# A change to a kernel

A Trainium2 kernel in Tile. Each change is traced through the code before it is run; then its result is given, and at the end why.

## The inputs

From the reference program:

~~~python
D_MODEL = 1024
BATCH = 1
SEQ = 1024
DEPTH = 1
N_MIXERS = 2
N_A_LAYERS = (DEPTH + N_MIXERS - 1) // N_MIXERS
N_B_LAYERS = DEPTH // N_MIXERS
A_HEADS = D_MODEL // 128
A_HEAD_DIM = 128
A_V_DIM = 128
Q_RANK = 256
KV_RANK = 256
IDX_HEADS = 8
IDX_DIM = 64
TOPK_MAX = 256
Q_BLOCK = 128
A_IN = Q_RANK + KV_RANK + IDX_DIM + IDX_HEADS
NUM_BUCKETS = 32
MAX_DISTANCE = 128
G_HEADS = 4
G_KD = D_MODEL // 2
G_VD = D_MODEL
G_DK = G_KD // G_HEADS
G_DV = G_VD // G_HEADS
G_RANK = 16
GATE_TAU = 16.0
CHUNK = 64
B_IN = 2 * G_KD + 2 * G_VD + G_RANK
D_FF = 2816
CONV_WIDTH = 3
EPS = 1e-6
kernel_name = "hybrid_dsa_gla_convffn"
_drawn_inputs = setup_inputs
def setup_inputs(seed: int = 0) -> dict:
    key = jax.random.key(seed)
    ks = iter(jax.random.split(key, 40))
    f32 = jnp.float32
    def w(shape, fan_in):
        return jax.random.normal(next(ks), shape, f32) * fan_in ** -0.5
    def gain(shape):
        return 1.0 + 0.05 * jax.random.normal(next(ks), shape, f32)
    def small(shape, s=0.02):
        return s * jax.random.normal(next(ks), shape, f32)
    nA, nB = N_A_LAYERS, N_B_LAYERS
    return {
        "x": jax.random.normal(next(ks), (BATCH, SEQ, D_MODEL), f32),
        "c": jax.random.normal(next(ks), (BATCH, D_MODEL), f32),
        "rel_bias": small((NUM_BUCKETS, A_HEADS), 0.2),
        "a_w_in": w((nA, D_MODEL, A_IN), D_MODEL),
        "a_g_cq": gain((nA, Q_RANK)),
        "a_g_ckv": gain((nA, KV_RANK)),
        "a_w_uq": w((nA, Q_RANK, A_HEADS * A_HEAD_DIM), Q_RANK),
        "a_w_uk": w((nA, A_HEADS, A_HEAD_DIM, KV_RANK), A_HEAD_DIM),
        "a_w_uv": w((nA, A_HEADS, KV_RANK, A_V_DIM), KV_RANK),
        "a_w_qi": w((nA, Q_RANK, IDX_HEADS * IDX_DIM), Q_RANK),
        "a_w_o": w((nA, A_HEADS * A_V_DIM, D_MODEL), A_HEADS * A_V_DIM),
        "b_w_in": w((nB, D_MODEL, B_IN), D_MODEL),
        "b_w_g2": w((nB, G_RANK, G_KD), G_RANK),
        "b_b_g": small((nB, G_KD)),
        "b_g_norm": gain((nB, G_VD)),
        "b_w_o": w((nB, G_VD, D_MODEL), G_VD),
        "ada_w": w((DEPTH, D_MODEL, 6 * D_MODEL), D_MODEL),
        "ada_b": small((DEPTH, 6 * D_MODEL)),
        "g_mix": gain((DEPTH, D_MODEL)),
        "g_ffn": gain((DEPTH, D_MODEL)),
        "f_w_in": w((DEPTH, D_MODEL, 2 * D_FF), D_MODEL),
        "f_conv_w": w((DEPTH, CONV_WIDTH, D_FF), CONV_WIDTH),
        "f_conv_b": small((DEPTH, D_FF)),
        "f_w_out": w((DEPTH, D_FF, D_MODEL), D_FF),
        "g_final": gain((D_MODEL,)),
    }
def setup_inputs(seed=0):
    import zlib
    import numpy as np
    out = dict(_drawn_inputs(seed))
    spreads = {}
    factors = {'rel_bias': 4.442, 'a_g_cq': 4.461, 'a_g_ckv': 3.092, 'g_mix': 3.35, 'f_conv_b': 6.658}
    for name, (base, spread) in spreads.items():
        noise = np.random.default_rng([zlib.crc32(name.encode()), seed]).standard_normal(out[name].shape)
        drawn = base * np.exp(spread * noise) if base else spread * noise
        out[name] = __import__('jax').numpy.asarray(drawn.astype(out[name].dtype))
    for name, factor in factors.items():
        out[name] = (out[name] * factor).astype(out[name].dtype)
    return out
~~~

## The kernel

This version passes the check below. Parts that the changes do not touch are left out, as marked.

~~~python
import heapq
import math
from contextlib import ExitStack
import numpy as np
import concourse.bass as bass
import concourse.tile as tile
from concourse import mybir
F = mybir.dt.float32
R = mybir.dt.float32r
U = mybir.dt.uint32
BF = mybir.dt.bfloat16
AF = mybir.ActivationFunctionType
OP = mybir.AluOpType
T, D, P = 1024, 1024, 128
NT, KD = T // P, D // P
H, HD, RANK = 8, 128, 256
IH, ID = 8, 64
A_IN = 584
NSEL = 256
DFF = 2816
NF = DFF // P
EPS = 1e-6
MASKED = -1.0e30
NEAR = 2 * P
NSLOT = 35
PASSES = 5
FILL_A = 5
FILL_1 = (8, 14, 22, 24, 31)
FILL_2 = (0, 3, 4, 6, 8, 8, 12)
SPLIT = 6
WARM = (57, 5, 2, 13)
LAGS = ((0, 0), (1, 2), (2, 4), (3, 5))
STEPS_D = (0, 2, 4, 6, 9, 10, 13, 14, 16, 18)
# ... lines 34 to 41 stand in the diff
WO_AT = (31, 35, 38, 41, 44, 46, 48, 50)
I32 = mybir.dt.int32
LATER = (2.5, 1.0, 2.5)
LEAD = 2
D_LAG = 5
DEFER = 0
XE = 'QQQQQQQD'
NCOPY = 8
COLN = 1
COLS = {"s0": (0, 1, 0, 256), "s1": (2, 1, 256, 256), "s2": (4, 1, 512, 512), "h0": (8, 0, 0, 512),
        "h1": (12, 0, 512, 512)}
FOLD = 'DDDPDPPP'
SH_POOL = (2, 3, 5, 7)
CUT_3 = 6
CUT_4 = 4
CUT_7 = 2
FREE = "AGD"
NW = 'PDDDPPDD'
W2B_DVE = {(6, 1), (4, 1), (5, 1), (6, 0)}
# ... lines 61 to 68 stand in the diff
    in_order = set("PADG")
    class Engine:
        def __init__(self, engine, name):
            self.engine, self.name = engine, name
        def __getattr__(self, op):
            f = getattr(self.engine, op)
            if not callable(f):
                return f
            def issue(*args, **kw):
                r = f(*args, **kw)
                if self.name in in_order:
                    tc.keep_in_program_order(r)
                return r
            return issue
    pe, act, dve, pool = [Engine(e, n) for e, n in zip((nc.tensor, nc.scalar, nc.vector, nc.gpsimd), "PADG")]
    const = ctx.enter_context(tc.tile_pool(name="const", bufs=1))
    big_pool = ctx.enter_context(tc.tile_pool(name="big", bufs=2))
    slots = ctx.enter_context(tc.tile_pool(name="slots", bufs=NSLOT))
    dram = ctx.enter_context(tc.tile_pool(name="dram", bufs=1, space=bass.MemoryType.DRAM))
    psum_ctx = ctx.enter_context(ExitStack())
    psum = psum_ctx.enter_context(tc.tile_pool(name="psum", bufs=4, space=bass.MemoryType.PSUM))
    def big(shape, dt, name):
        return big_pool.tile(shape, dt, name=name, tag="big")
    def slot(shape, dt, name):
        return slots.tile(shape, dt, name=name, tag="slot")
    def bank2(name):
        return psum.tile([P, 1024], F, name=name, tag="ps")
    def bank1(name):
        return bank2(name)[:, :512]
    def col(n, name, dt=F):
        return const.tile([P, n], dt, name=name)
    def cyc(n, name, bufs, dt=F):
        return const.tile([P, n], dt, name=name, tag=name, bufs=bufs)
    def split(dst_h, dst_l, src, low):
        act.copy(dst_h, src)
        low.tensor_tensor(dst_l, src, dst_h.bitcast(F), op=OP.subtract)
# ... lines 105 to 108 left out
    def pipelined(units, order):
        depth = max(lag for _, lag in order)
# ... lines 111 to 142 left out
    def ada_load(m, k):
        w = slot([P, 1024], F, f"ada{m}_{k}")
        nc.sync.dma_start(w, a["ada_w"][k * P:(k + 1) * P, m * D:(m + 1) * D])
# ... lines 146 to 151 left out
    def ada_cols(acc, m, name, ks=range(KD)):
        n = len(ks)
        ps = bank1("adac") if n * COLN <= 512 else bank2("adac")
        for i, k in enumerate(ks):
# ... lines 156 to 159 left out
    def ada_row(acc, m, name, halves=None):
        row = slot([P, 1024], F, name)
        nc.sync.dma_start(row, bass.AP(tensor=a["ada_b"].tensor, offset=a["ada_b"].offset + m * D,
                                       ap=[[0, P], [1, D]]))
        ps = halves or [bank2("adar").rearrange("p (n c) -> p n c", n=2)[:, j] for j in range(2)]
        for j in range(2):
            js = slice(j * 512, (j + 1) * 512)
            pe.matmul(ps[j], ones, acc[:, js], start=True, stop=True)
            dve.tensor_tensor(row[:, js], ps[j], row[:, js], op=OP.add)
        return row
    ada = {}
    def ada_piece(m, k):
        if k == 0:
            ada[m] = slot([P, 1024], F, f"acc{m}")
        ada_step(ada[m], ada_load(m, k), k)
    def rstd(ss, n, width, name):
        t = cyc(width, name, 4)
        dve.tensor_scalar(t, ss, 1.0 / n, EPS, op0=OP.mult, op1=OP.add)
        r = cyc(width, name + "r", 4)
        pool.tensor_tensor(r, t, mhalf.to_broadcast([P, width]), op=OP.pow)
        return r
    def bc(cols):
        return cols[:, :, None].to_broadcast([P, cols.shape[-1], P])
    def norm(src, e="D"):
        ss = cyc(1, "ss", 4)
        xn = slot([P, 1024], F, "xn")
        act.activation(xn, src, AF.Square, accum_out=ss)
        rs = rstd(ss, D, 1, "rx")
        if e == "A":
            act.activation(xn, src, AF.Copy, scale=rs)
        else:
            {"D": dve, "P": pool}[e].tensor_scalar(xn, src, rs, None, op0=OP.mult)
# ... lines 192 to 196 left out
    def load_xt(t):
        xts[t] = slot([P, KD, P], F, f"xt{t}")
        nc.sync.dma_start(xts[t], a["xt"][t])
    def split_x(t):
        hts[t] = slot([P, KD, P], R, "h_h"), slot([P, KD, P], R, "h_l")
        h, lo = hts[t]
        if XE[t] == "P":
            pool.tensor_copy(h, xts[t])
            pool.tensor_tensor(lo, xts[t], h.bitcast(F), op=OP.subtract)
        else:
            split(h, lo, xts[t], {"D": dve, "Q": pool}[XE[t]])
    def stats(t):
        ss = cyc(1, "ss", 4)
        act.activation(x_in[t], x_in[t], AF.Square, accum_out=ss)
        m = cyc(1, "rx", 4)
        dve.tensor_scalar(m, ss, 1.0 / D, EPS, op0=OP.mult, op1=OP.add)
        rms[t] = cyc(1, "rxx", 8)
        pool.tensor_tensor(rms[t], m, mhalf, op=OP.pow)
    blocks = {}
    def block_load(name):
        i0, m, c0, w = COLS[name]
        ws = []
        for i in range(w // P):
            ws.append(slot([P, D // w, w], F, f"ad{name}{i}"))
            nc.sync.dma_start(ws[-1], a["ada_c"][i0 + i].rearrange("p (b w) -> p b w", w=w))
        blocks[name] = [ws, slot([P, w], F, f"ac{name}"), None]
    def block_acc(name, ks=range(KD)):
        ws, acc, _ = blocks[name]
# ... lines 225 to 227 left out
    def block_cols(name):
        _, m, c0, w = COLS[name]
        acc = blocks[name][1]
        n, k0 = w // P, c0 // P
        ps = bank1("adac")
# ... lines 233 to 240 left out
    win = [slot([P, A_IN], F, f"win{k}") for k in range(KD)]
# ... lines 242 to 256 left out
    win_h = big([P, KD, A_IN], R, "win_h")
    win_l = big([P, KD, A_IN], R, "win_l")
    a_ms = {}
    def fold_cols(name):
        _, _, c0, w = COLS[name]
# ... lines 262 to 267 left out
    def fold(*ks):
        for k in ks:
            if FOLD[k] == "D":
                act.activation(win_h[:, k], win[k], AF.Copy, scale=a_ms[k])
                dve.scalar_tensor_tensor(win_l[:, k], win[k], a_ms[k], win_h[:, k].bitcast(F),
                                         op0=OP.mult, op1=OP.subtract)
            else:
                w = slot([P, A_IN], F, "wins")
                act.activation(w, win[k], AF.Copy, scale=a_ms[k])
# ... lines 277 to 279 left out
    def shift_part(name):
        k0 = COLS[name][2] // P
        sh_m = block_cols(name)
        for i in range(COLS[name][3] // P):
            k = k0 + i
            if k in SH_POOL:
# ... lines 286 to 288 left out
                act.activation(w, win[k], AF.Copy, scale=sh_m[:, i:i + 1])
                if w is not part_p:
                    pool.tensor_tensor(part_p, part_p, w, op=OP.add)
            elif k == 0:
# ... lines 293 to 296 left out
    def shift_row():
        ps = bank2("shr")
# ... lines 299 to 301 left out
        act.copy(sh_row[:, 0:256], ps[:, 0:256])
        act.copy(sh_row[:, 256:584], ps[:, 512:840])
# ... lines 304 to 306 left out
    w_abs = mis(NT * IH).rearrange("p (t h) -> p t h", t=NT)
    w_sgn = mis(NT * IH).rearrange("p (t h) -> p t h", t=NT)
    c_w = (IH ** -0.5) * (ID ** -0.5)
    ps_a, cn_a = {}, {}
    def a_mm(t, ks=range(KD)):
# ... lines 312 to 314 left out
        ps = ps_a[t]
        if len(ks) == 2:
            for i in range(3):
                for k in ks:
                    lhs, rhs = (h_l if i == 1 else h_h), (win_l if i == 2 else win_h)
                    for o0, c0, n in ((0, 0, 256), (512, 256, 328)):
                        pe.matmul(ps[:, o0:o0 + n], lhs[:, k], rhs[:, k, c0:c0 + n],
                                  start=k == 0 and i == 0, stop=k == KD - 1 and i == 2)
            return
        for k in ks:
            for o0, c0, n in ((0, 0, 256), (512, 256, 328)):
                three(ps[:, o0:o0 + n], h_h[:, k], h_l[:, k], win_h[:, k, c0:c0 + n], win_l[:, k, c0:c0 + n],
                      k == 0, k == KD - 1)
    raws = {}
    def a_raw(t):
        ps = ps_a[t]
        raws[t] = raw = slot([P, A_IN], F, "raw")
        if t < NCOPY:
            act.copy(raw[:, 0:256], ps[:, 0:256])
            act.copy(raw[:, 256:584], ps[:, 512:840])
        else:
            for c, o in ((slice(0, 256), 0), (slice(256, 584), 256)):
                dve.scalar_tensor_tensor(raw[:, c], ps[:, c.start + o:c.stop + o], rms[t], sh_row[:, c],
                                         op0=OP.mult, op1=OP.add)
    def a_norm(t):
        raw = raws[t]
        ss = cyc(2, "ss2", 4)
        cn_a[t] = cn = slot([P, 640], F, "cn")
        if t < NCOPY:
            dve.scalar_tensor_tensor(raw, raw, rms[t], sh_row, op0=OP.mult, op1=OP.add)
        act.activation(cn[:, 0:256], raw[:, 0:256], AF.Square, accum_out=ss[:, 0:1])
        act.activation(cn[:, 256:512], raw[:, 256:512], AF.Square, accum_out=ss[:, 1:2])
        rs = rstd(ss, RANK, 2, "rc")
        act.copy(cn[:, 512:640].rearrange("p (r j) -> p r j", r=2),
                 raw[:, None, 512:576].to_broadcast([P, 2, ID]))
        dve.tensor_scalar(cn[:, 0:256], raw[:, 0:256], rs[:, 0:1], None, op0=OP.mult)
        dve.tensor_scalar(cn[:, 256:512], raw[:, 256:512], rs[:, 1:2], None, op0=OP.mult)
        wi = cyc(IH, "wi", 2)
        dve.tensor_scalar(wi, raw[:, 576:584], c_w, None, op0=OP.mult)
# ... lines 354 to 356 left out
    def a_ct(t):
        cn = cn_a[t]
        hf, o = divmod(t, 4)
        if o == 0:
            for d, nm in ((cq_h, "cqh"), (cq_l, "cql"), (ck_h, "ckh"), (ck_l, "ckl")):
                d[hf] = slot([P, 2, 512], R, f"{nm}{hf}")
# ... lines 363 to 365 left out
        cs = slot([P, 4, P], F, "cs")
        for j, g in ((0, gcq), (2, gckv)):
            dve.tensor_tensor(cs[:, j:j + 2], pt[:, j * P:(j + 2) * P].rearrange("p (k t) -> p k t", k=2),
                              bc(g), op=OP.mult)
        sl = slice(o * P, (o + 1) * P)
        split(cq_h[hf][:, :, sl], cq_l[hf][:, :, sl], cs[:, 0:2], dve)
        split(ck_h[hf][:, :, sl], ck_l[hf][:, :, sl], cs[:, 2:4], dve)
        ts = slice(t * P, (t + 1) * P)
        act.copy(ki_h[:, ts], pt[:, 512:640])
        dve.tensor_tensor(ki_l[:, ts], pt[:, 512:640], ki_h[:, ts].bitcast(F), op=OP.subtract)
    def load_w2(src, c0, name):
        w = slot([P, 2, 512], F, name)
        nc.sync.dma_start(w, src.rearrange("(k p) n -> p k n", p=P)[:, :, c0:c0 + 512])
# ... lines 379 to 387 left out
    def warm(n):
        ps = bank1("warm")
        for _ in range(n):
# ... lines 391 to 485 left out
    vv = big([P, NT, H * HD], F, "vv")
    wq_h, wq_l = wq
    def unit_kq(name, g, h, dst, ch, cl, scale):
        wh, wl = w_now[name, g]
        for hf in range(2):
# ... lines 491 to 495 left out
            if scale:
                act.activation(half_t, ps, AF.Copy, scale=scale)
            else:
                act.copy(half_t, ps)
    def unit_v(g, t):
        wh, wl = w_now["w_uv", g]
        for u in (t, t + 1):
            ps = bank1("vp")
            hf, o = divmod(u, 4)
            for k in range(2):
                sl = slice(o * P, (o + 1) * P)
                three(ps, ck_h[hf][:, k, sl], ck_l[hf][:, k, sl], wh[:, k], wl[:, k], k == 0, k == 1)
            act.copy(vv[:, u, g * 512:(g + 1) * 512], ps)
    qt = {}
    fill = []
    for t0 in (0, 4):
        for g in range(2):
            for t in (t0, t0 + 2):
                fill.append((("w_uv", g), lambda g=g, t=t: unit_v(g, t)))
    for g in range(2):
        for h in range(4):
            fill.append((("w_ukt", g), lambda g=g, h=h: unit_kq("w_ukt", g, h, kt[:, 4 * g + h], ck_h, ck_l, None)))
    for g in range(2):
        for h in range(4):
            fill.append((("w_uq", g), lambda g=g, h=h: unit_kq("w_uq", g, h, qt[4 * g + h], cq_h, cq_l, HD ** -0.5)))
    keys = [("w_uv", 0), ("w_uv", 1), ("w_ukt", 0), ("w_ukt", 1), ("w_uq", 0), ("w_uq", 1)]
    def run_fill():
# ... lines 523 to 525 left out
        if all(k != key for k, _ in fill) and i + 3 < len(keys):
            prep(keys[i + 3])
    qi = [slot([P, 1024], R, f"qi{h}") for h in range(IH)]
    def q_idx(hf):
        t0 = 256 if hf == 0 else 0
        for j in range(4):
            ps = bank1("qi")
            ta, tb = qi[2 * j], qi[2 * j + 1]
# ... lines 534 to 537 left out
            v = slice(hf * 512 + t0, hf * 512 + 512)
            act.copy(ta[0:64, v], o[0:64])
            act.copy(tb[64:128, v], o[64:128])
            dve.tensor_tensor(ta[64:128, v], o[0:64], ta[0:64, v].bitcast(F), op=OP.subtract)
            dve.tensor_tensor(tb[0:64, v], o[64:128], tb[64:128, v].bitcast(F), op=OP.subtract)
# ... lines 543 to 546 left out
    ps = bank1("rb")
    pe.matmul(ps[0:H, 0:384], relb, oneh, start=True, stop=True)
    line = slot([H, 384], F, "line")
    act.copy(line, ps[0:H, 0:384])
    skew = dram.tile([H, P, 384], F, name="skew")
    nc.sync.dma_start(skew, line[:, None, :].to_broadcast([H, P, 384]))
# ... lines 553 to 569 left out
    def b_unit(t, h):
# ... lines 571 to 573 left out
        ps = bank2("ix")
# ... lines 575 to 580 left out
        act.activation(rl[:, :n], ps[:, :n], AF.Relu, scale=w_abs[:, t, h:h + 1])
# ... lines 582 to 589 left out
    def exact(tiles, thr):
# ... lines 591 to 598 left out
        def count(op, lim):
            for i, t in enumerate(tiles):
# ... lines 601 to 614 left out
        for i, t in enumerate(tiles):
# ... lines 616 to 624 left out
    def topk(tiles, passes):
        m = len(tiles)
        small_end.append(misc_end[0])
# ... lines 628 to 631 left out
        for i, t in enumerate(tiles):
# ... lines 633 to 637 left out
        pool.tensor_tensor(sd, sd, half.to_broadcast([P, m]), op=OP.pow)
# ... lines 639 to 654 left out
        junks = [mis(256, mybir.dt.uint8) for _ in range(2)]
        def count(out, share=False):
            if share:
                dve.tensor_scalar(nthr, thr, -1.0, None, op0=OP.mult)
                for i, t in enumerate(tiles):
# ... lines 660 to 664 left out
            for i, t in enumerate(tiles):
# ... lines 666 to 670 left out
            if share:
                for i, t in enumerate(tiles):
# ... lines 673 to 675 left out
        def wide(mask):
            return mask[:, None, :].to_broadcast([P, 2, m])
        for it in range(passes):
# ... lines 679 to 683 left out
            if it + 1 < passes:
                dve.tensor_tensor(t1, lo[:, 1], hi[:, 1], op=OP.subtract)
                dve.reciprocal(t1, t1)
                dve.tensor_tensor(t2, hi[:, 0], lo[:, 0], op=OP.subtract)
# ... lines 688 to 706 left out
        for i, t in enumerate(tiles):
            n = (t + 1) * P
            pen = slot([P, 1024], F, "pen")
            act.activation(pen[:, :n], score[t][:, :n], AF.Relu, scale=steep[:, i:i + 1], bias=t2[:, i:i + 1])
            dve.scalar_tensor_tensor(pen[:, :n], score[t][:, :n], sg[:, i:i + 1], pen[:, :n],
                                     op0=OP.mult, op1=OP.subtract)
# ... lines 713 to 732 left out
        for i, t in enumerate(tiles):
# ... lines 734 to 741 left out
    def load_near():
        for i in range(2):
            near.append(slot([P, 4, NEAR], F, f"near{i}"))
            nc.sync.dma_start(near[i], bass.AP(tensor=skew.tensor, offset=skew.offset + 4 * i * P * 384 + 127,
                                               ap=[[383, P], [P * 384, 4], [1, NEAR]]))
    def make_mn(t, i):
        mns[t, i] = mn = slot([P, 4, NEAR], F, "mn")
        nb = near[i]
        if t < 2:
# ... lines 751 to 753 left out
            pool.tensor_tensor(mn[:, :, j0:j0 + P], nb[:, :, P:], tri[:, None, :].to_broadcast([P, 4, P]), op=OP.add)
        else:
            n = (t + 1) * P
            pool.tensor_tensor(mn, nb, score[t][:, None, n - NEAR:n].to_broadcast([P, 4, NEAR]), op=OP.add)
    def small_d(h):
        st = {}
        at = ((0, 0, P), (1, P, 2 * P))
        def qk():
# ... lines 762 to 765 left out
            mx = cyc(2, "mx", 4)
            st["rs"] = rs = cyc(4, "rsm", 4)
            for t, c0, n in at:
                dve.tensor_tensor_reduce(out=lg[:, c0:c0 + n], in0=ps[:, c0:c0 + n],
                                         in1=mns[t, h // 4][:, h % 4, :n], scale=-1.0,
                                         scalar=3.0e38, op0=OP.add, op1=OP.min, accum_out=mx[:, t:t + 1])
            for t, c0, n in at:
                act.activation(lg[:, c0:c0 + n], lg[:, c0:c0 + n], AF.Exp, bias=mx[:, t:t + 1], scale=-1.0,
                               accum_out=rs[:, t:t + 1])
# ... lines 775 to 777 left out
        def tr():
            for k in range(3):
                pe.transpose(st["ps"][:, 512 + k * P:512 + (k + 1) * P], st["lg"][:, k * P:(k + 1) * P], ident)
            act.copy(st["lg"][:, 512:896], st["ps"][:, 512:896])
            dve.reciprocal(st["rs"][:, 2:4], st["rs"][:, 0:2])
        def pv():
            for t, c0, n in at:
# ... lines 785 to 788 left out
                act.activation(o_sb[t][:, h], po, AF.Copy, scale=st["rs"][:, 2 + t:3 + t])
        return qk, tr, pv
    def interleave(work, gen, steps, first=0):
        done = 0
        for i, f in enumerate(work):
            f()
            while gen is not None and done < (i + 1 - first) * steps / (len(work) - first):
                done += 1
# ... lines 797 to 799 left out
    def drain(gen):
        if gen is not None:
            for _ in gen:
# ... lines 803 to 806 left out
    def with_fills(work, at):
        out = []
        for i, f in enumerate(work):
# ... lines 810 to 830 left out
    def stages_d(t, h):
# ... lines 832 to 835 left out
        def qk():
# ... lines 837 to 843 left out
            mx = cyc(2, "mx", 4)
            dve.tensor_tensor_reduce(out=lg[:, far:n], in0=pl[:, far:n], in1=mn[:, :nn], scale=-1.0, scalar=3.0e38,
                                     op0=OP.add, op1=OP.min, accum_out=mx[:, 0:1])
            m = mx[:, 0:1]
            if far:
                dve.tensor_tensor_reduce(out=lg[:, :far], in0=pl[:, :far], in1=score[t][:, :far], scale=-1.0,
                                         scalar=mx[:, 0:1], op0=OP.add, op1=OP.min, accum_out=mx[:, 1:2])
                m = mx[:, 1:2]
            if h == 0:
                rsum_t[t] = cyc(H, "rsum", 4)
            act.activation(lg[:, :n], lg[:, :n], AF.Exp, bias=m, scale=-1.0, accum_out=rsum_t[t][:, h:h + 1])
        def tr():
# ... lines 856 to 860 left out
            act.copy(st["p"][:, :n], pt[:, :n])
# ... lines 862 to 864 left out
            po = po_t[t, h // 4][:, h % 4 * HD:(h % 4 + 1) * HD]
            for k in range(t + 1):
                pe.matmul(po, st["p"][:, k * P:(k + 1) * P], vv[:, k, h * HD:(h + 1) * HD],
                          start=k == 0, stop=k == t)
        def fin():
            if h == 0:
                o_sb[t] = slot([P, H, HD], F, f"o{t}")
            if h % 4 == 3:
                h4 = slice(h - 3, h + 1)
                rinv = cyc(4, "rinv", 4)
                dve.reciprocal(rinv, rsum_t[t][:, h4])
                dve.tensor_tensor(o_sb[t][:, h4], po_t[t, h // 4].rearrange("p (h v) -> p h v", h=4),
                                  rinv[:, :, None].to_broadcast([P, 4, HD]), op=OP.mult)
        return [qk, tr, pv, fin]
    units = [stages_d(t, h) for t in range(2, NT) for h in range(H)]
    wo = []
    def prep_wo(gt_m):
        k = len(wo)
        w = slot([P, 1024], F, f"wo{k}")
        nc.sync.dma_start(w, a["w_o"][k * P:(k + 1) * P, :])
        pool.tensor_tensor(w, w, gt_m, op=OP.mult)
        wh = slot([P, 1024], R, f"woh{k}")
        wl = slot([P, 1024], R, f"wol{k}")
        split(wh, wl, w, pool)
        wo.append((wh, wl))
    side = {}
    def at(r, f):
        side.setdefault(r, []).append(f)
# ... lines 893 to 899 stand in the diff
        at(r, lambda: prep_wo(ada["gt_m"]))
    for t in range(NT):
        for i in range(2):
            if t >= 2:
                at(max(0, 8 * (t - 2) + 4 * i - 6), lambda t=t, i=i: make_mn(t, i))
    search = topk(tuple(range(SPLIT, NT)), PASSES)
    for r in range(len(units) + LAGS[-1][1]):
        if search is not None and r in STEPS_D:
            for _ in range(STEPS_D.count(r)):
                next(search, 0)
        if r == max(STEPS_D) + 1:
            drain(search)
            search = None
        for f in side.get(r, []):
            f()
        for s, lag in LAGS:
            if 0 <= r - lag < len(units):
                units[r - lag][s]()
    a_f = col(8, "a_f")
    dve.scalar_tensor_tensor(a_f, ada["sc_f"], 1.0, gffn, op0=OP.add, op1=OP.mult)
    ada["a_f"] = a_f
    sh_f = ada["sh_f"]
    x1d = [dram.tile([P, D], F, name=f"x1d{t}") for t in range(NT)]
    x_r = {}
    hm = {}
    ost, xn1 = {}, {}
    def load_xr(t):
        x_r[t] = slot([P, 1024], F, f"xr{t}")
        nc.sync.dma_start(x_r[t], a["x"][t * P:(t + 1) * P, :])
    def w0(t):
        if t == 0:
            load_xr(0)
        if t + 1 < NT:
            load_xr(t + 1)
        pt = bank2("ot")
        for k in range(KD):
            pe.transpose(pt[:, k * P:(k + 1) * P], o_sb[t][:, k], ident)
        o_h = slot([P, KD, P], R, "o_h")
        o_l = slot([P, KD, P], R, "o_l")
        ost[t] = o_h, o_l
        split(o_h, o_l, pt.rearrange("p (k t) -> p k t", k=KD), dve)
    def w1(t):
        o_h, o_l = ost[t]
        ps = bank2("wo")
        for j in range(2):
            js = slice(j * 512, (j + 1) * 512)
            for k in range(KD):
                three(ps[:, js], o_h[:, k], o_l[:, k], wo[k][0][:, js], wo[k][1][:, js], k == 0, k == KD - 1)
        x1 = x_r[t]
        dve.tensor_tensor(x1, ps, x1, op=OP.add)
# ... lines 950 to 952 left out
    def comb_big(names):
        t = big([P, 4, 4, 512], R, "comb")
        for i, nm in enumerate(names):
            h, l = t[:, 2 * i], t[:, 2 * i + 1]
            comb[nm] = (lambda k, h=h: h[:, k]), (lambda k, l=l: l[:, k]), h, l
    def w2a(t, halves):
        hf, o = divmod(t, 4)
        hm[t] = g = slot([P, KD, P], F, f"hm{t}")
        for k in range(KD):
            pe.transpose(halves[k // 4][:, k % 4], xn1[t][:, k * P:(k + 1) * P], ident)
        if t in HM_ACT:
            for k in range(KD):
                act.activation(g[:, k], halves[k // 4][:, k % 4], AF.Identity, bias=sh_f[:, k:k + 1], scale=a_f[:, k:k + 1])
        else:
            for i in range(2):
                ks = slice(4 * i, 4 * i + 4)
                dve.tensor_tensor(g[:, ks], halves[i], bc(ada["a_f"][:, ks]), op=OP.mult)
            dve.tensor_tensor(g, g, bc(sh_f), op=OP.add)
    def w2b(t):
# ... lines 972 to 974 left out
        sl = slice(o * P, (o + 1) * P)
        base = g[:, 4 * hf:4 * hf + 4]
        ph, plo = comb[plain][2][:, :, sl], comb[plain][3][:, :, sl]
        act.copy(ph, base)
        oh, olo = comb[other][2][:, :, sl], comb[other][3][:, :, sl]
        diff = slot([P, 4, P], F, "diff")
        dve.tensor_tensor(diff, g[:, 4 - 4 * hf:8 - 4 * hf], base, op=OP.subtract)
        act.copy(oh, diff)
        e0, e1 = [dve if (t, i) in W2B_DVE else pool for i in range(2)]
        e0.tensor_tensor(plo, base, ph.bitcast(F), op=OP.subtract)
        e1.tensor_tensor(olo, diff, oh.bitcast(F), op=OP.subtract)
    raw, pair = {}, {}
    def load_up(c, j):
        raw[c, j] = w = slot([P, 2, 4, P], F, f"fw{c}_{j}")
# ... lines 989 to 991 left out
    prods = [
# ... lines 993 to 997 left out
        (blk(0, 1), blk(1, 1), OP.subtract, "s7"),
        (blk(1, 0), blk(0, 0), OP.subtract, "s6"),
    ]
    wsum, nsum = {}, [0]
    def prep_sum(c, i):
        b0, b1, op, _ = prods[i]
        pair[c, i] = None
        if b1 is None:
            wsum[c, i] = raw[c, b0[0]][:, b0[1]]
        else:
            wsum[c, i] = ring[:, nsum[0] % 2]
            nsum[0] += 1
            pool.tensor_tensor(wsum[c, i], raw[c, b0[0]][:, b0[1]], raw[c, b1[0]][:, b1[1]], op=op)
    def prep_split(c, i):
        if (c, i) not in pair:
            prep_sum(c, i)
        pair[c, i] = w = slot([P, 2, 4, P], R, f"pr{c}_{i}")
        split(w[:, 0], w[:, 1], wsum[c, i], dve if (i in UP_LOW_DVE[c >= NF - 2]) else pool)
    ut, vt, st, bank_of = {}, {}, {}, {}
    def bank(name):
        return banks.tile([P, 512], F, name=name, tag="bk")
    def product(c, i):
        bank_of[c, i] = ps = bank(f"m{i}")
# ... lines 1021 to 1024 left out
    lo_t, hi_t = slice(0, 512), slice(512, 1024)
    def after(c, i):
        m = bank_of.get((c, i))
        if i == 1:
            vt[c] = slot([P, T], F, "v")
            act.copy(vt[c][:, hi_t], m)
            dve.tensor_tensor(vt[c][:, lo_t], bank_of[c, 0], vt[c][:, hi_t], op=OP.add)
        elif i == 2:
            ut[c] = slot([P, T], F, "u")
            act.copy(ut[c][:, lo_t], m)
        elif i == 3:
            u, v = ut[c], vt[c]
            dve.tensor_tensor(u[:, hi_t], m, u[:, lo_t], op=OP.add)
            dve.tensor_tensor(u[:, lo_t], u[:, lo_t], bank_of[c, 0], op=OP.subtract)
            dve.tensor_tensor(v[:, hi_t], v[:, hi_t], m, op=OP.subtract)
        elif i == 4:
            dve.tensor_tensor(ut[c][:, lo_t], m, ut[c][:, lo_t], op=OP.subtract)
            dve.tensor_tensor(vt[c][:, hi_t], m, vt[c][:, hi_t], op=OP.subtract)
        elif i == 5:
            u = ut[c]
            dve.tensor_tensor(u[:, lo_t], m, u[:, lo_t], op=OP.add)
            cw = [convw[:, j * NF + c:j * NF + c + 1] for j in range(3)]
            st[c] = s = slot([P, T], F, "conv")
            act.activation(s, u, AF.Identity, bias=convb[:, c:c + 1], scale=cw[2])
            def taps():
                dve.scalar_tensor_tensor(s[:, 1:], u[:, :T - 1], cw[1], s[:, 1:], op0=OP.mult, op1=OP.add)
                dve.scalar_tensor_tensor(s[:, 2:], u[:, :T - 2], cw[0], s[:, 2:], op0=OP.mult, op1=OP.add)
                act.activation(s, s, AF.Gelu)
            later(LATER[0], taps)
        elif i == 6:
            v = vt[c]
            dve.tensor_tensor(v[:, hi_t], m, v[:, hi_t], op=OP.add)
            def gate():
                s = st[c]
                dve.tensor_tensor(s, s, v, op=OP.mult)
                q = c // 2
                if c % 2 == 0:
                    nc.sync.dma_start(ga[1, q // 2][q % 2], s[:, lo_t])
                else:
                    nc.sync.dma_start(ga[2, q // 2][q % 2], s[:, lo_t])
                    nc.sync.dma_start(ga[4, q // 2][q % 2], s[:, hi_t])
                    later(LATER[1], lambda: a_sums(q))
            later(LATER[1], gate)
    NP = NF // 2
    ND = (NP + 1) // 2
    ga = {(i, d): dram.tile([2, P, 512], F, name=f"ga{i}_{d}") for i in range(1, 8) for d in range(ND)}
    def a_sums(q):
        g0, g1 = st[2 * q], st[2 * q + 1]
        sa, sb = slot([P, 2, 512], F, "sa"), slot([P, 2, 512], F, "sb")
        for o, x, y, op, i in ((sa[:, 0], g0[:, hi_t], g1[:, hi_t], OP.add, 5), (sa[:, 1], sa[:, 0], g0[:, lo_t], OP.subtract, 6),
                               (sb[:, 0], g0[:, lo_t], g0[:, hi_t], OP.subtract, 7),
# ... lines 1076 to 1081 stand in the diff
        heapq.heappush(events, (clock[0] + dt, serial[0], f))
    def on_pe(dur, f):
        while events and events[0][0] <= clock[0]:
            heapq.heappop(events)[2]()
        f()
        clock[0] += dur
    comb_big(("b11", "s4"))
    comb_big(("b22", "s3"))
    for r in range(NT):
        w0(r)
        if r == NT - 2:
            load_up(0, 1)
        if r == NT - 1:
            ring = slot([P, 2, 4, P], F, "ring")
            prep_split(0, 0)
            prep_sum(0, 1)
            prep_split(0, 1)
        if r >= 1:
            w1(r - 1)
# ... lines 1101 to 1106 stand in the diff
    def two_banks():
        return [bank("xt").rearrange("p (k t) -> p k t", k=4) for _ in range(2)]
    sums = {}
    terms = {"s1": (0, 4), "s7": (4, 4), "s6": (0, 0)}
    def sum_tile(nm, o):
        if o == 0:
            sums[nm] = [slot([P, 2, 512], F, f"{nm}s{i}") for i in range(2)]
        sl = slice(o * P, (o + 1) * P)
        x, y = terms[nm]
        for i in range(2):
            dve.tensor_tensor(sums[nm][i][:, :, sl], hm[o][:, x + 2 * i:x + 2 * i + 2],
                              hm[4 + o][:, y + 2 * i:y + 2 * i + 2], op=OP.add)
    def sum_split(nm):
        h, lo = [], []
        for i in range(2):
            h.append(slot([P, 2, 512], R, f"{nm}h{i}"))
            lo.append(slot([P, 2, 512], R, f"{nm}l{i}"))
            act.copy(h[i], sums[nm][i])
            dve.tensor_tensor(lo[i], sums[nm][i], h[i].bitcast(F), op=OP.subtract)
        comb[nm] = (lambda k: h[k // 2][:, k % 2]), (lambda k: lo[k // 2][:, k % 2])
    load_up(1, 1)
    w2a(NT - 2, two_banks())
    product(0, 0)
    load_up(0, 0)
    prep_sum(1, 1)
    prep_split(1, 0)
    w2b(NT - 2)
    prep_split(1, 1)
    prep_sum(0, 2)
    for nm in ("s1", "s7"):
        for o in range(2):
            sum_tile(nm, o)
    product(0, 1)
    w2a(NT - 1, two_banks())
    product(1, 0)
    after(0, 1)
    w2b(NT - 1)
    prep_split(0, 2)
    prep_split(0, 3)
    prep_sum(0, 4)
    for nm in ("s1", "s7"):
        for o in range(2, 4):
            sum_tile(nm, o)
    product(1, 1)
    sum_split("s1")
    after(1, 1)
    prep_split(0, 4)
    prep_sum(0, 5)
    for o in range(4):
        sum_tile("s6", o)
    sum_split("s7")
    prep_split(0, 5)
    prep_sum(0, 6)
    sum_split("s6")
    prep_split(0, 6)
    seq = [(0, i) for i in range(2, 7)] + [(1, i) for i in range(2, 7)]
    seq += [(c, i) for c in range(2, NF) for i in range(7)]
# ... lines 1164 to 1181 stand in the diff
            _, _, f, arg = plan.pop(0)
            f(*arg)
    def steps(p):
        c, i = seq[p]
        q = p + LEAD
        for n in range(p, min(q + 2, len(seq))):
            if seq[n] not in summed:
                summed.add(seq[n])
                prep_sum(*seq[n])
        for n in range(p, min(q + 1, len(seq))):
            if seq[n] not in prepared:
                prepared.add(seq[n])
# ... lines 1194 to 1231 stand in the diff
            rings.extend(big([P, 4, 2, 2, 512], R, f"ring{x}") for x in "ab")
        parts = []
        for r, w, nm in ((rings[0], raw_a[n], "a"), (rings[1], raw_b[n], "b")):
            if n >= len(dseq) - 2:
                h, lo = slot([P, 2, 512], R, nm + "h"), slot([P, 2, 512], R, nm + "l")
            else:
                h, lo = r[:, n % 4, 0], r[:, n % 4, 1]
            h, lo = h[:, :pairs(d)], lo[:, :pairs(d)]
            split(h, lo, w, dve)
            parts += [h, lo]
        ops[n] = parts
    def d_mm(n, o, ps):
        i, d = dseq[n]
        oo = slice(o * P, (o + 1) * P)
        ah, al, bh, bl = ops[n]
        for q in range(pairs(d)):
            three(ps, ah[:, q, oo], al[:, q, oo], bh[:, q], bl[:, q], d == 0 and q == 0, 2 * d + q == NP - 1)
    yt, z6, xb, sst = {}, {}, {}, {}
    def z_of(o):
# ... lines 1251 to 1317 stand in the diff
    t_mm = 2.56 / 12
    start, now = [], 2.56 * len(seq)
    for n, (i, d) in enumerate(dseq):
        start.append(now)
        late = n - (len(dseq) - ND)
# ... lines 1323 to 1338 stand in the diff
        after(c, i)
    gfin = slot([P, D], F, "gfin")
    nc.sync.dma_start(gfin, bass.AP(tensor=a["g_final"].tensor, offset=a["g_final"].offset, ap=[[0, P], [1, D]]))
    for k, i in enumerate(D_ORDER):
        ps = [bank(f"d{o}") for o in range(4)]
        major = range(ND) if k < len(D_ORDER) - 1 else range(2)
        for d in major:
            n = k * ND + d
            for o in range(4):
                on_pe(3 * pairs(d) * t_mm, lambda: d_mm(n, o, ps[o]))
                if d == ND - 1:
                    evict(i, o, ps[o])
        if k == len(D_ORDER) - 1:
            for o in range(4):
                for d in range(2, ND):
                    on_pe(3 * pairs(d) * t_mm, lambda: d_mm(k * ND + d, o, ps[o]))
                evict(i, o, ps[o])
    while events:
        clock[0] = max(clock[0], events[0][0])
        heapq.heappop(events)[2]()
def _constants():
    dist = 255 - np.arange(384)
    n = np.maximum(dist, 0)
    ratio = np.log(np.maximum(n, 1).astype(np.float32) / np.float32(16)) / np.float32(math.log(8.0))
    large = np.minimum(16 + (ratio * 16).astype(np.int32), 31)
    bucket = np.where(n < 16, n, large)
    hot = (np.arange(32)[:, None] == bucket[None, :]).astype(np.float32)
    hot[31] -= 1.0
    tri = np.where(np.arange(P)[None, :] > np.arange(P)[:, None], MASKED, 0.0).astype(np.float32)
    return {"ident": np.eye(P, dtype=np.float32), "tri": tri, "onehot": hot,
            "order": (-1.2e-38 * (1 + np.arange(T))).astype(np.float32)}
def _quantiles():
    n = (np.arange(2, NT)[None, :] * P + np.arange(P)[:, None] + 1).astype(np.float64)
    lo, hi = np.full(n.shape, -6.0), np.full(n.shape, 6.0)
    erf = np.vectorize(math.erf)
    for _ in range(50):
# ... lines 1375 to 1379 left out
def _arrays(i):
# ... lines 1381 to 1383 left out
    def blocks(w):
        out = np.empty((16, P, D), w.dtype)
        for i0, m, c0, n in COLS.values():
            v = w[:, m * D + c0:m * D + c0 + n].reshape(n // P, D // n, P, n)
            out[i0:i0 + n // P] = v.transpose(0, 2, 1, 3).reshape(n // P, P, D)
        return out
    small = np.concatenate([
        cols(i["c"][0], 8), cols(i["ada_b"][0], 48), cols(i["g_mix"][0], 8), cols(i["g_ffn"][0], 8),
        cols(i["a_g_cq"][0], 2), cols(i["a_g_ckv"][0], 2),
        cols(i["f_conv_w"][0].reshape(-1), 3 * NF), cols(i["f_conv_b"][0], NF), _quantiles()[0],
        np.tile(np.arange(8, dtype=np.float32), (P, 1)), _quantiles()[1]], axis=1)
    arrays = {
        "x": i["x"][0], "xt": i["x"][0].reshape(NT, P, KD, P).transpose(0, 3, 2, 1), "small": small, "ada_w": i["ada_w"][0], "ada_b": i["ada_b"][0],
"ada_c": blocks(i["ada_w"][0]),
# ... lines 1398 to 1402 left out
        "f_w_in": i["f_w_in"][0].reshape(KD, P, 2, NF, P).transpose(3, 1, 2, 0, 4).reshape(NF, P, 2, KD * P),
        "f_w_out": i["f_w_out"][0], "g_final": i["g_final"],
# ... lines 1405 to 1407 left out
def kernel(**inputs):
# ... lines 1409 to 1414 left out
    aps["out"] = nc.dram_tensor("out_0", (T, D), F, kind="ExternalOutput").ap()
# ... lines 1416 to 1418 left out
    return r.results[0]["out_0"].reshape(1, T, D)
~~~

## The check

Each version is built for the chip and then run in the instruction-level simulator with its race detector on. The run must end, and the outputs must be finite and agree with the reference within bounds. A version can fail by a data race, a semaphore race, a deadlock, NaN or inf, wrong values, a read of memory that it has not written, or a refusal by the build. The simulator fills memory that was never written with NaN and refuses most reads of bytes that still belong to an earlier tile. Tile gives a tile its slot at its first write; tiles of one tag take their slots in the order in which the code first writes them, while other ready work may be reordered; a deadlock over slots is found when the kernel is built.

## Change 1, to the kernel above

~~~diff
--- before.py
+++ after.py
@@ -34,8 +34,7 @@
 STEEP = 2.0 ** 26
 TOPK_STEPS = 28
 ADA0 = 20
-ADA_M = ((0, "gt_m", 2), (1, "sh_f", 3), (2, "sc_f", 4))
-GT_F = (21, 8)
+ADA_M = ((0, "gt_m", 2), (1, "sh_f", 3), (2, "sc_f", 4), (3, "gt_f", 5))
 ADA_DONE = (3, 4, 3, 4)
 ADA_STEP = 0.8
 ON_ACT = (5, 7)
@@ -61,8 +60,9 @@
 HM_ACT = (3, 6, 7)
 LOAD_AT = (3, 3)
 UP_LOW_DVE = ((3,), (3, 6))
-D_ORDER = (1, 5, 6, 4, 7, 3, 2)
-D_LOAD, D_SUM, D_SPLIT = 16.0, 11.0, 7.0
+D_ORDER = (1, 2, 5, 6, 3, 7, 4)
+D_LOAD, D_SPLIT = 16.0, 7.0
+T_AT = (2, 2, 2, 1, 1, 1, 1, 1)
 FIN_LAG = (1.3, 0.3)
 def body(ctx, tc, a):
     nc = tc.nc
@@ -893,7 +893,7 @@
     for i, nm, m in ADA_M:
         for k in range(KD):
             at(int(ADA0 + ADA_STEP * (KD * i + k)), lambda m=m, k=k: ada_piece(m, k))
-        done = ada_row if m == 2 else ada_cols
+        done = ada_row if m in (2, 5) else ada_cols
         at(int(ADA0 + ADA_STEP * KD * (i + 1)) + ADA_DONE[i],
            lambda m=m, nm=nm, done=done: ada.__setitem__(nm, done(ada[m], m, nm)))
     for r in WO_AT:
@@ -1076,6 +1076,19 @@
                                (sb[:, 1], g1[:, lo_t], sa[:, 1], OP.subtract, 3)):
             dve.tensor_tensor(o, x, y, op=op)
             nc.sync.dma_start(ga[i, q // 2][q % 2], o)
+    wt = {(i, d): dram.tile([2, P, 512], F, name=f"wt{i}_{d}") for i in range(4, 8) for d in range(ND)}
+    def w_sums(q):
+        b1, b2 = [slot([P, D], F, f"wb{c}") for c in range(2)]
+        for c, b in enumerate((b1, b2)):
+            nc.sync.dma_start(b, a["f_w_out"][(2 * q + c) * P:(2 * q + c + 1) * P])
+        for i, o, x, y, op in ((5, b1[:, lo_t], b1[:, hi_t], b1[:, lo_t], OP.subtract),
+                               (7, b1[:, hi_t], b2[:, hi_t], b1[:, hi_t], OP.subtract),
+                               (6, b2[:, hi_t], b2[:, hi_t], b1[:, lo_t], OP.subtract),
+                               (4, b2[:, lo_t], b2[:, lo_t], b2[:, hi_t], OP.subtract)):
+            dve.tensor_tensor(o, x, y, op=op)
+            if i == 4:
+                dve.tensor_tensor(o, o, ada["gt_f"][:, lo_t], op=OP.mult)
+            nc.sync.dma_start(wt[i, q // 2][q % 2], o)
     clock, events, serial = [0.0], [], [0]
     def later(dt, f):
         serial[0] += 1
@@ -1101,6 +1114,8 @@
         if r >= 2:
             w2a(r - 2, [bank1("xt").rearrange("p (k t) -> p k t", k=4) for _ in range(2)])
             w2b(r - 2)
+        for q in range(sum(T_AT[:r]), sum(T_AT[:r + 1])):
+            w_sums(q)
     w1(NT - 1)
     psum_ctx.close()
     banks = ctx.enter_context(tc.tile_pool(name="banks", bufs=8, space=bass.MemoryType.PSUM))
@@ -1164,18 +1179,11 @@
     prepared = {(0, i) for i in range(7)} | {(1, 0), (1, 1)}
     summed = set(prepared)
     loaded = {(0, 0), (0, 1), (1, 1)}
-    def gt_f_piece(k):
-        if k < KD:
-            ada_piece(5, k)
-        else:
-            ada["gt_f"] = ada_row(ada[5], 5, "gt_f", [bank("adar") for _ in range(2)])
     plan = []
     for c in range(NF):
         for at_i, j in zip(LOAD_AT, (1, 0)):
             if c + 1 < NF and (c + 1, j) not in loaded:
                 plan.append((7 * c + at_i, c, load_up, (c + 1, j)))
-    for k in range(KD + 1):
-        plan.append((GT_F[0] + GT_F[1] * k, NF, gt_f_piece, (k,)))
     plan.sort(key=lambda e: e[:2])
     def run_plan(now):
         while plan and plan[0][0] <= now:
@@ -1194,38 +1202,20 @@
                 prep_split(*seq[n])
         run_plan(7 * c + i)
     dseq = [(i, d) for i in D_ORDER for d in range(ND)]
-    b_of = {1: (0, 0), 5: (0, 1), 6: (1, 1), 4: (1, 0), 7: (1, 1), 3: (1, 1), 2: (1, 0)}
-    tb, raw_a, raw_b, raw_c, ops, rings = {}, {}, {}, {}, {}, []
+    b_of = {1: (0, 0), 2: (1, 0), 3: (1, 1)}
+    raw_a, raw_b, ops, rings = {}, {}, {}, []
     def pairs(d):
         return min(2, NP - 2 * d)
-    def load_b(d, k, n, name):
-        w = slot([P, 2, 512], F, name)
-        src = a["f_w_out"][4 * d * P:(4 * d + 2 * pairs(d)) * P].rearrange("(q c p) n -> p q c n", c=2, p=P)
-        nc.sync.dma_start(w[:, :pairs(d)], src[:, :, k, n * 512:(n + 1) * 512])
-        return w[:, :pairs(d)]
     def d_load(n):
         i, d = dseq[n]
-        w = slot([P, 2, 512], F, "da")
-        raw_a[n] = w[:, :pairs(d)]
-        nc.sync.dma_start(raw_a[n], ga[i, d].rearrange("q p t -> p q t")[:, :pairs(d)])
-        if i == 1:
-            raw_b[n] = tb[d] = load_b(d, 0, 0, f"tb{d}")
-        else:
-            raw_b[n] = load_b(d, *b_of[i], "db")
-        if i == 7:
-            raw_c[n] = load_b(d, 0, 1, "dc")
-    def d_sum(n):
-        i, d = dseq[n]
-        b = raw_b[n]
-        if i in (5, 6):
-            pool.tensor_tensor(tb[d], b, tb[d], op=OP.subtract)
-            raw_b[n] = tb[d]
-        elif i == 4:
-            pool.tensor_tensor(b, b, tb[d], op=OP.subtract)
-        elif i == 7:
-            pool.tensor_tensor(b, b, raw_c[n], op=OP.subtract)
-        elif i == 2:
-            pool.tensor_tensor(b, b, ada["gt_f"][:, None, lo_t].to_broadcast([P, pairs(d), 512]), op=OP.mult)
+        for raw, nm in ((raw_a, "da"), (raw_b, "db")):
+            raw[n] = slot([P, 2, 512], F, nm)[:, :pairs(d)]
+            if nm == "da" or i not in b_of:
+                nc.sync.dma_start(raw[n], (ga if nm == "da" else wt)[i, d].rearrange("q p t -> p q t")[:, :pairs(d)])
+            else:
+                k, c = b_of[i]
+                src = a["f_w_out"][4 * d * P:(4 * d + 2 * pairs(d)) * P].rearrange("(q c p) n -> p q c n", c=2, p=P)
+                nc.sync.dma_start(raw[n], src[:, :, k, c * 512:(c + 1) * 512])
     def d_split(n):
         i, d = dseq[n]
         if not rings:
@@ -1251,67 +1241,70 @@
         return z6[o // 2][:, o % 2]
     def evict(i, o, ps):
         if i == 1:
-            yt[o] = slot([P, D], F, f"y{o}")
-            act.copy(yt[o][:, lo_t], ps)
-        elif i == 5:
-            act.copy(yt[o][:, hi_t], ps)
-        elif i == 6:
             if o % 2 == 0:
                 z6[o // 2] = slot([P, 2, 512], F, f"z{o // 2}")
-            dve.tensor_tensor(z_of(o), ps, yt[o][:, lo_t], op=OP.add)
-            pool.tensor_tensor(yt[o][:, hi_t], yt[o][:, hi_t], z_of(o), op=OP.add)
-        elif i == 4:
+            act.copy(z_of(o), ps)
+        elif i == 2:
+            yt[o] = slot([P, D], F, f"y{o}")
+            dve.tensor_tensor(yt[o][:, lo_t], ps, z_of(o), op=OP.add)
+            later(FIN_LAG[0] + 5.0 * o, lambda: residual(o, lo_t))
+        elif i == 5:
             yt[4 + o] = slot([P, D], F, f"y{4 + o}")
-            dve.tensor_tensor(yt[4 + o][:, lo_t], ps, z_of(o), op=OP.add)
+            act.copy(yt[4 + o][:, hi_t], ps)
+        elif i == 6:
+            y = yt[4 + o][:, hi_t]
+            dve.tensor_tensor(z_of(o), ps, z_of(o), op=OP.add)
+            dve.tensor_tensor(y, y, z_of(o), op=OP.add)
+        elif i == 3:
+            dve.tensor_tensor(yt[o][:, hi_t], ps, yt[4 + o][:, hi_t], op=OP.add)
+            later(FIN_LAG[0] + 5.0 * o, lambda: residual(o, hi_t))
+            later(FIN_LAG[0] + 5.0 * o + 4, lambda: square(o, slice(0, D), 0))
+            later(FIN_LAG[0] + 5.0 * o + 7, lambda: finish(o))
         elif i == 7:
             y = yt[4 + o]
-            dve.tensor_tensor(y[:, lo_t], ps, y[:, lo_t], op=OP.add)
-            dve.tensor_tensor(y[:, hi_t], ps, yt[o][:, hi_t], op=OP.add)
-            later(FIN_LAG[0], lambda: residual(4 + o, slice(0, D)))
-            later(FIN_LAG[0] + 5.0 * (o + 1), lambda: finish(4 + o, (slice(0, D),)))
-        elif i == 3:
-            y = yt[o][:, hi_t]
+            dve.tensor_tensor(y[:, hi_t], ps, y[:, hi_t], op=OP.add)
+            dve.tensor_tensor(z_of(o), ps, z_of(o), op=OP.add)
+            later(FIN_LAG[0] + 5.0 * o, lambda: residual(4 + o, hi_t))
+            later(FIN_LAG[0] + 5.0 * o + 2, lambda: residual(4 + o, lo_t, z_of(o)))
+            later(FIN_LAG[0] + 5.0 * o + 4, lambda: square(4 + o, hi_t, 1))
+            if o == 3:
+                later(FIN_LAG[0] + 5.0 * o + 5,
+                      lambda: dve.tensor_tensor(yt[7][:, hi_t], yt[7][:, hi_t], gfin[:, hi_t], op=OP.mult))
+        else:
+            y = yt[4 + o][:, lo_t]
             dve.tensor_tensor(y, ps, y, op=OP.add)
-            later(FIN_LAG[0] + 2.0 * o, lambda: residual(o, hi_t))
-            later(FIN_LAG[0] + 2.0 * o + 4, lambda: square(o, hi_t, 1))
-        else:
-            y = yt[o][:, lo_t]
-            dve.tensor_tensor(y, ps, y, op=OP.add)
-            square(o, lo_t, 0)
-            finish(o, (lo_t, hi_t) if o == 3 else (slice(0, D),))
+            square(4 + o, lo_t, 0)
+            if o == 3:
+                dve.tensor_tensor(y, y, gfin[:, lo_t], op=OP.mult)
+            finish(4 + o)
     def load_x1(t):
         xb[t] = slot([P, D], F, f"xb{t}")
         nc.sync.dma_start(xb[t], x1d[t])
-    def residual(t, cs):
+    def residual(t, cs, z=None):
         y = yt[t][:, cs]
-        pool.tensor_tensor(y, y, ada["gt_f"][:, cs], op=OP.mult)
-        pool.tensor_tensor(y, y, xb[t][:, cs], op=OP.add)
+        pool.tensor_tensor(y, y if z is None else z, ada["gt_f"][:, cs], op=OP.mult)
+        dve.tensor_tensor(y, y, xb[t][:, cs], op=OP.add)
     def square(t, cs, j):
         if t not in sst:
-            sst[t] = cyc(2, "ss2", 4), cyc(2, "rc", 4)
+            sst[t] = cyc(2, "ssf", 8), cyc(2, "rcf", 8)
         sq = slot([P, D], F, "sq")
         act.activation(sq[:, cs], yt[t][:, cs], AF.Square, scale=D ** -0.5, accum_out=sst[t][0][:, j:j + 1])
-    def finish(t, parts):
-        if len(parts) == 1 and t >= 4:
-            square(t, parts[0], 0)
+    def finish(t):
         ss, rs = sst[t]
-        if t >= 4:
+        if t < 4:
             pool.tensor_scalar(rs[:, 0:1], ss[:, 0:1], EPS, None, op0=OP.add)
         else:
             pool.tensor_scalar(rs[:, 0:1], ss[:, 0:1], ss[:, 1:2], EPS, op0=OP.add, op1=OP.add)
         pool.tensor_tensor(rs[:, 1:2], rs[:, 0:1], mhalf, op=OP.pow)
         y = yt[t]
-        for cs in parts:
-            if len(parts) > 1:
-                (dve if cs.start else pool).tensor_tensor(y[:, cs], y[:, cs], gfin[:, cs], op=OP.mult)
-        for cs in parts:
-            if len(parts) == 1:
-                dve.scalar_tensor_tensor(y, y, rs[:, 1:2], gfin, op0=OP.mult, op1=OP.mult)
-            elif cs.start:
-                act.activation(y[:, cs], y[:, cs], AF.Copy, scale=rs[:, 1:2])
-            else:
-                dve.tensor_scalar(y[:, cs], y[:, cs], rs[:, 1:2], None, op0=OP.mult)
-            (nc.scalar if len(parts) > 1 and cs.start else nc.sync).dma_start(a["out"][t * P:(t + 1) * P, cs], y[:, cs])
+        if t < NT - 1:
+            dve.scalar_tensor_tensor(y, y, rs[:, 1:2], gfin, op0=OP.mult, op1=OP.mult)
+            nc.sync.dma_start(a["out"][t * P:(t + 1) * P], y)
+            return
+        act.activation(y[:, hi_t], y[:, hi_t], AF.Copy, scale=rs[:, 1:2])
+        dve.tensor_scalar(y[:, lo_t], y[:, lo_t], rs[:, 1:2], None, op0=OP.mult)
+        nc.scalar.dma_start(a["out"][t * P:(t + 1) * P, hi_t], y[:, hi_t])
+        nc.sync.dma_start(a["out"][t * P:(t + 1) * P, lo_t], y[:, lo_t])
     def at_clock(t, f):
         serial[0] += 1
         heapq.heappush(events, (t, serial[0], f))
@@ -1323,16 +1316,11 @@
         now += (3 * 2 if late >= 2 else 24 if pairs(d) == 2 else 12) * t_mm
     for n in range(len(dseq)):
         at_clock(start[n] - D_LOAD, lambda n=n: d_load(n))
-        at_clock(start[n] - D_SUM, lambda n=n: d_sum(n))
         at_clock(start[n] - D_SPLIT, lambda n=n: d_split(n))
     for k, i in enumerate(D_ORDER):
-        if i == 7:
+        if i in (5, 7):
             for t in range(4):
-                at_clock(start[k * ND + 2] + 4.0 * t, lambda t=t: load_x1(4 + t))
-        if i == 3:
-            for t in range(4):
-                at_clock(start[k * ND] + 4.0 * t, lambda t=t: load_x1(t))
-                at_clock(start[k * ND] + 4.0 * t + 4, lambda t=t: residual(t, lo_t))
+                at_clock(start[k * ND] + 4.0 * t - 10, lambda t=t, h=i == 7: load_x1(4 * h + t))
     for p, (c, i) in enumerate(seq):
         steps(p)
         on_pe(2.56, lambda: product(c, i))
~~~

### Trace

1. The diff, in order.
- `ADA_M` gains `(3, "gt_f", 5)` and `GT_F` goes: slots, PSUM tag `ps`.
- `D_ORDER` changes, `D_SUM` goes, `T_AT` is new.
- `ada_row` now serves m = 2 and 5.
- `wt` DRAM tiles and `w_sums` are added: tiles `wb0`, `wb1` of tag `slot`.
- The output-projection loop calls `w_sums`.
- `gt_f_piece` leaves the plan.
- `b_of`, `d_load` and `d_sum` change: `tb` and `raw_c` go.
- `evict`, `residual`, `square` and `finish` change: tags `ssf` and `rcf`, eight bufs each.
- The clock events for `d_sum` and `load_x1` change.

2. Does the fourth `ADA_M` entry run in time? `ADA_DONE = (3, 4, 3, 4)` already has index 3. Pieces go to r = int(20 + 0.8·24) = 39 up to int(20 + 0.8·31) = 44. The row goes to int(20 + 25.6) + 4 = 49. The loop runs `len(units) + 5` = 53 trips, r = 0..52, so it is reached. `ada_row` with `halves=None` takes one two-bank tile, writes 512 columns to each bank, and adds into the loaded row. The first reader of `ada["gt_f"]` is `w_sums` in the following loop, so name and bytes exist.

3. Do slots run out in attention? At r = 44 the visible holdings are `wo` 10, `o` tiles 7, about 4 `qi`-era query tiles if those are slots, one score, two `mn`, about five logits tiles, `gt_m` 1, accumulator 1, loaded piece 1, and `prep_wo`'s temporary 1. That is about 32 of 35. At r = 49 there are 14 `wo`, 8 `o`, `gt_m`, `acc5`, the new row and a few logits: under 30. The allocations of `qt` and the logits are in omitted lines, so this total is partly estimated and no cycle is shown.

4. Is `w_sums` right algebraically and complete? Call the weight blocks B11, B12 (even rows) and B21, B22 (odd rows). The steps give: i=5, `b1` low = B12−B11 = T1; i=7, `b1` high = B22−B12 = T3; i=6, `b2` high = B22−T1 = T2; i=4, `b2` low = B21−T2, then times `gt_f` low. Each later step reads an old half that is still intact, or the new one it wants: T3 reads B12 before replacing it, and T2 reads `b1` low after T1. No half is rewritten after its store is issued, since the i=4 scaling precedes its DMA. `T_AT` sums to 11 = NP: r=0 covers q 0,1; r=3 covers q 6; r=7 covers q 10. Operands are fp32 SBUF on VectorE with a DMA to DRAM, which is legal.

5. Does a tail read unwritten DRAM? For d = 5 only q = 10 exists, so `wt[i, 5][0]` is written and `[1]` is not. `pairs(5)` = min(2, 1) = 1, and `d_load` slices `[:, :1]` on both the source and `raw[n]`. The unwritten half is never read. The Trainium skill's page "DMA: Bandwidth & Descriptors" says DMAs through one engine are not ordered and a dependent DMA must wait on the completion semaphore. Here both ends are Tile-tracked DRAM pool tiles, so the tracked dependency supplies that wait.

6. Slots in the output-projection loop. At r = 7, when `w_sums(10)` starts, the tiles whose release comes later are: `wo` 16, `o_h`/`o_l` of 7 2, `xr7` 1, `xn` of 6 1, `hm0..5` 6, `gt_f` 1, `fw0_1` 1, `ring` 1, and `pr0_0`, `pr0_1` 2. That is 31, and the two `wb` tiles make 33. At a middle trip, r = 3: `wo` 16, `o4..o7` 4, split 2, `xr` 2, `xn` 1, `hm` 2, `gt_f` 1 = 28, plus 2. A second call adds at most two more `wb` tiles. This closes below 35.

7. The up-projection now holds `gt_f` from c = 0. The old plan held an accumulator plus a loaded piece from position 21, so from there the new holding is no larger. Around the combination build, the listed tiles are 12 split halves, about 5 pairs, 2 `vt`, 3 raws, `ring`, `gt_f`: about 24.

8. Are the products combined rightly? The A keys are ga5 = A21+A22, ga6 = ga5−A11, ga7 = A11−A21, ga3 = A12−ga6, ga4 = A22. `b_of` gives 1:B11, 2:B21, 3:B22. The trips of `evict` are:
- i=1: z = M1. i=2: low of `yt[o]` = M2+M1 = C11.
- i=5: high of `yt[4+o]` = M5. i=6: z = M1+M6, and high = M5+z.
- i=3: high of `yt[o]` = M3+M1+M6+M5 = C12.
- i=7: high of `yt[4+o]` gains M7, giving C22; z = M1+M6+M7.
- i=4: A22·(B21−T2) is added with the plus sign, giving C21.

The gate also agrees: only the low half of rows 4..7 receives an already scaled i=4 product, while `residual(..., lo_t, z_of(o))` scales z itself.

9. Do the events fire in order? One product family takes 5·5.12 + 2.56 = 28.16. Relative to the end of i=7, its evictions stand at −1.92 + 0.64·o. The low residual is due at 1.38, 7.02, 12.66, 18.30. The i=4 evictions come at about 14.7, 19.2, 23.7, 28.2. Each low half is therefore written before `evict(4, o)` reads it. For o = 3: high residual at 16.3, high square at 20.3, gain multiply at 21.3, low eviction at 28.2. The square reads before the gain lands.

10. `load_x1` for t = 0..3 is due at start of i=5 plus −10, −6, −2, 2; the low residuals are due near −0.6, 5.0, 10.7, 16.3. Rows 4..7 load relative to the start of i=7, which was 28.16 before the residuals' reference, well ahead. For i=3, residual, square and finish come at +0, +4, +7. Parameter `o` belongs to each `evict` call, so the lambdas bind correctly.

11. Operand rules in the new tail: every VectorE instruction has one PSUM input, with z or y in SBUF; pool instructions touch only SBUF. `finish` for t < 4 reads only column 0, written by the full-width square; for t ≥ 4 both columns are written, 1 then 0. Row 7 multiplies both halves by `gfin` before scaling and skips the fused form, so the gain applies once.

12. Slots in the down projection: z 2, `yt` 8, `xb` up to 8, `gt_f`, `gfin`, about 4 raws, `sq`, and 8 split tiles for the last two n: 33. The first four `xb` are freed by then, leaving more room.

13. Space: slots are 35·4096 = 143360 B and the big pool 2·32768 = 65536 B, together 208896 B. Sixteen new small tiles, at 32 B each if padded so, add 512 B to the constants. The rest of the constants stands in omitted lines, so the total cannot be formed; growth is small but this is the least certain place.

14. Weighing: algebra, coverage, event order and first writers all close. Remaining risks are a slot cycle near r = 44 and the constant space, neither shown by printed lines. The riskiest new access is the read of `wt` by `d_load`, closed by `T_AT` summing to 11 and the `pairs(d)` slice. The forecast is a pass.

Verdict before the run: it passes the check (chance of passing: 70 in 100).

### Result

The version was refused by the build.

~~~text
ValueError: Not enough space for pool "slots" with 140 kb per partition, max_allocated=0 in MemoryType.SB. There was 139.8125 kb per partition left
  Pool allocated at kernel.py:86
  line 1404, in kernel: with tile.TileContext(nc, schedule_with_timeline_sim=True) as tc, ExitStack() as ctx:
~~~

## Trying a fix

Step 13 named this place as least certain without forming the total. The message puts pool "slots" at 140 kb, which is `NSLOT` 35 times 4096 B, against 139.8125 kb left: 192 B short. Neither `slots` nor `big` grew. The change's only new `const` tags come from `sst[t] = cyc(2, "ssf", 8), cyc(2, "rcf", 8)`: sixteen tiles, 512 B at 32 B each. The unchanged tags `ss2` and `rc`, same width with four buffers, still exist through `a_norm` and `rstd`, so nothing was given back. A repair must free at least 192 B and leave the statistics valid. Reusing the two old tags frees all of it. Four buffers suffice, because rows 0..3 finish before row 4 is squared. Dropping a slot would instead thin the 35 that the trace needs.

~~~diff
--- before.py
+++ after.py
@@ -1287,5 +1287,5 @@
     def square(t, cs, j):
         if t not in sst:
-            sst[t] = cyc(2, "ssf", 8), cyc(2, "rcf", 8)
+            sst[t] = cyc(2, "ss2", 4), cyc(2, "rc", 4)
         sq = slot([P, D], F, "sq")
         act.activation(sq[:, cs], yt[t][:, cs], AF.Square, scale=D ** -0.5, accum_out=sst[t][0][:, j:j + 1])
~~~

The constants return to the passing kernel's size: 512 B come back, about 140.31 kb are left and 140 are asked. The new risk is reuse after four tiles. Counted from the end of i=3, `finish(3)` is due near 23.3 and `square(4, hi_t, 1)` near 31.5, so each reused tile has had its last reader issued. A slot cycle in attention or the later loops could still have been hidden, but the counts there stay at or below 34 of 35. Chance of passing: 85 in 100.

The patched version passed the check.

The run confirms that the two old tags close the space fault, with no second refusal, race or wrong value behind it; the patched version was not run on a chip. The patch cures the fault and gives up only the eight-deep rotation. "the 35 that the trace needs" is false: its highest count is 33. "at or below 34 of 35" rests partly on left-out attention lines, so it is a guess.

## Why change 1 failed

`cyc` makes the name the tag, and a tag holds its own `bufs` slots in the pool for the whole kernel, whichever phase uses it. A pool is placed only if all of its slots fit in what the earlier pools leave. Before the change, the final statistics shared `"ss2"` and `"rc"` with `a_norm` and `rstd`, so they took no bytes of their own, and 320 B were spare.

On a chip. The build refuses this version, so no program exists and nothing reaches a chip.

The trace in hindsight. Step 13 reached the right place and did not follow it through. It computed 143360 B for the slots, 65536 B for the big pool and 512 B for sixteen small tiles, then wrote "growth is small but this is the least certain place". It never set the sum against the usable size. Step 14 kept the constant space as a remaining risk, yet forecast a pass, and the build refuted that forecast.

The absolute total of `const` is not printed, so the margin could not be read off exactly. The printed code still gave a warning: slots and big alone take 208896 B of the roughly 208 KiB (212992 B) that the Trainium skill's page "SBUF — State Buffer" calls usable. That leaves about 4096 B for every constant and column tile, and 512 B is an eighth of it. The added tags also bought nothing needed: the patched version passed with the two old tags and four bufs each.

Step 11's "every VectorE instruction has one PSUM input" is too wide: `dve.tensor_tensor(y, y, z_of(o), op=OP.add)` and the VectorE line of `residual` have none. The rule is at most one tensor input from PSUM, and the new tail keeps it.

To carry over. When a change adds a tag to a pool in a kernel whose pools nearly fill SBUF, count the padded bytes of each new tag's tile times its bufs against the bytes that remain, and look for an existing tag of the same width whose lifetimes permit reuse.
